# A change to a kernel

A Trainium2 kernel in raw Bass. Each change is traced through the code before it is run; then its result is given, and at the end why.

## The inputs

From the reference program:

~~~python
D_MODEL = 1024
BATCH = 1
SEQ = 2048
DEPTH = 1
DEC_BATCH = 8
DEC_SEQ = 1
PAST_LEN = 16384
PAGE_SIZE = 128
D_MIX = D_MODEL
W_A = D_MIX // 2
W_B = D_MIX - W_A
CHUNK = 128
H_A = 4
P_A = W_A // H_A
GROUP_B = 16
G_B = W_B // GROUP_B
N_STATE = 64
D_IN = 2 * W_A + W_B
N_EXPERTS = 16
N_EXPERT_GROUPS = 4
EXPERTS_PER_GROUP = N_EXPERTS // N_EXPERT_GROUPS
TOP_K = 2
D_FF_EXPERT = D_MODEL // 4
DEEPNORM_ALPHA = (2 * DEPTH) ** 0.25
DEEPNORM_BETA = (8 * DEPTH) ** -0.25
LN_EPS = 1e-5
DT_MIN = 1e-3
DT_MAX = 1e-1
kernel_name = "hymba_gmlp_s5_sharedrouter_moe_step"
~~~

The reference program's inputs, by name, type and shape:

~~~text
x_prompt: float32 [1, 2048, 1024]
x_sample: float32 [8, 1, 1024]
state_ssm_re: float32 [1, 8, 32, 64]
state_ssm_im: float32 [1, 8, 32, 64]
w_in: float32 [1, 1024, 1536]
w_out: float32 [1, 1024, 1024]
ln_v_g: float32 [1, 512]
ln_v_b: float32 [1, 512]
w_s: float32 [1, 4, 128, 128]
b_s: float32 [1, 4, 128]
ssm_a_re: float32 [1, 32, 64]
ssm_a_im: float32 [1, 32, 64]
ssm_log_dt: float32 [1, 32]
ssm_b_re: float32 [1, 32, 64, 16]
ssm_b_im: float32 [1, 32, 64, 16]
ssm_c_re: float32 [1, 32, 16, 64]
ssm_c_im: float32 [1, 32, 16, 64]
ssm_d: float32 [1, 32, 16]
w_glu: float32 [1, 32, 16, 16]
b_glu: float32 [1, 32, 16]
ln1_g: float32 [1, 1024]
ln1_b: float32 [1, 1024]
ln2_g: float32 [1, 1024]
ln2_b: float32 [1, 1024]
w_router: float32 [1024, 16]
router_bias: float32 [16]
w_gate: float32 [1, 16, 1024, 256]
w_up: float32 [1, 16, 1024, 256]
w_down: float32 [1, 16, 256, 1024]
~~~

## The kernel

This version passes the check below. Parts that the changes do not touch are left out, as marked.

~~~python
from contextlib import ExitStack, contextmanager
import concourse.bass as bass
from concourse import mybir
P = 128
F32 = mybir.dt.float32
I32 = mybir.dt.int32
F32R = mybir.dt.float32r
HIGH = -4096
PARTS = ((0, 0), (0, 1), (1, 0))
U32 = mybir.dt.uint32
ACT = mybir.ActivationFunctionType
ALU = mybir.AluOpType
# ... lines 13 to 20 left out
G, Q, N = 32, 16, 64
PAIRS = G // 2
L = 16
# ... lines 24 to 29 left out
E = 16
# ... lines 31 to 51 left out
        self.engine, self.sem, self.n, self.base = engine, sem, 0, None
# ... lines 53 to 64 left out
        self.before, self.per = self.n, per
        self.base, self.n = i * per + self.before, 0
    def leave(self, times):
        assert self.n == self.per, f"{self.n} steps an iteration, not {self.per}"
        self.base, self.n = None, self.before + times * self.per
def hybrid_step(nc, a, o):
    ctx = ExitStack()
    with ctx, nc.allow_non_contiguous_dma(reason="small parameters are laid out by state"):
        KB = 1024
        keep = Place(nc, 17408)
        def sb(name, shape, dt=F32, where=keep):
            return where(name, shape, dt)
# ... lines 77 to 80 left out
        def sems(names):
            return [phase_sem(n) for n in names.split()]
# ... lines 83 to 125 left out
        base = keep.at
# ... lines 127 to 159 left out
        with phase() as ph:
# ... lines 161 to 165 left out
            (id_zero, id_ready, w_v_in, xs_in, prm_in, b_in, c_in, d_in,
# ... lines 167 to 169 left out
             wv_high, wv_low, wv_low_dve) = sems("""id_zero id_ready w_v_in
# ... lines 171 to 176 left out
            turned = [phase_sem(f"tile_turned{i}") for i in range(4)]
# ... lines 178 to 190 left out
            wd_high, wd_low = sems("a_wd_high a_wd_low")
# ... lines 192 to 294 left out
            def _(gp):
                gp.memset(ident[:], 0.0).then_inc(id_zero, 1)
                gp.wait_ge(id_zero, 1)
                gp.affine_select(out=ident[:], in_=ident[:], compare_op=ALU.not_equal, fill=1.0, base=0,
                                 pattern=[[-1, P]], channel_multiplier=1).then_inc(id_ready, 1)
# ... lines 300 to 311 left out
                gp.affine_select(out=d_row[:], in_=d_row[:], compare_op=ALU.is_equal, fill=0.0, base=Q - P,
                                 pattern=[[0, G], [-1, Q]], channel_multiplier=1).then_inc(d_masked, 1)
# ... lines 314 to 318 left out
                def q_pair(pair, b):
                    sh = [P, L, Q]
                    lr = lag_re[:, pair, :].unsqueeze(2).broadcast_to(sh)
                    li = lag_im[:, pair, :].unsqueeze(2).broadcast_to(sh)
                    cr = c_re[:, pair, :].unsqueeze(1).broadcast_to(sh)
                    cn = c_ni[:, pair, :].unsqueeze(1).broadcast_to(sh)
# ... lines 325 to 347 left out
            def _(act):
# ... lines 349 to 388 left out
                nc.scalar.mul(c_ni[:].rearrange("p a b -> p (a b)"), pc[:, 1, :], -1.0).then_inc(c_copied, 1)
# ... lines 390 to 415 left out
            def _(dve):
# ... lines 417 to 460 left out
                v.tensor_copy(prow[:, 2, :].rearrange("p (h n) -> p h n", h=2), ldt.unsqueeze(2).broadcast_to([PAIRS, 2, N])).then_inc(prm_row, 1)
# ... lines 462 to 465 left out
                def exp(out, x, k, r, whole):
# ... lines 467 to 476 left out
                    ch(v.tensor_scalar(whole, whole, 23, None, ALU.logical_shift_left))
# ... lines 478 to 509 left out
                while have < L:
                    sh = [P, have, PAIRS]
                    br, bi = (x[:, have, :].unsqueeze(1).broadcast_to(sh) for x in (p_re, p_im))
# ... lines 513 to 543 left out
                sh = [P, PAIRS, Q]
                zr, zi = (x.unsqueeze(2).broadcast_to(sh) for x in (T[12], T[14]))
# ... lines 546 to 562 left out
                def v_pair(pair, b):
                    sh = [P, L, Q]
                    lr, li = (x[:, pair, :].unsqueeze(2).broadcast_to(sh) for x in (lv_re, lv_im))
                    br, bi = (x[:, pair, :].unsqueeze(1).broadcast_to(sh) for x in (bb_re, bb_im))
# ... lines 567 to 726 left out
        with phase() as ph:
# ... lines 728 to 763 left out
            (ws_in, row_in, col_in, smp_in, ones_set, w_turned, w_copied, w_masked, rowsum, gate_b_set, v_prod, v_gelu,
             var_set, rstd_set, v_norm, gate_prod, gated, pool_gated, gt_set, toep_in, bdch, vs_prod, vs_gelu, vs_var, vs_rstd, vs_set,
             mixa_set, vs_stored, tables_set, us_zero, us_in) = sems("""ws_in row_in col_in smp_in ones_set w_turned w_copied w_masked rowsum
# ... lines 767 to 780 left out
            wd_high, wd_low = sems("b_wd_high b_wd_low")
# ... lines 782 to 831 left out
            def _(gp):
# ... lines 833 to 836 left out
                gp.affine_select(out=wst[:], in_=wst[:], compare_op=ALU.is_ge, fill=0.0, base=0,
                                 pattern=[[0, HA], [1, P]], channel_multiplier=-1).then_inc(w_masked, 1)
# ... lines 839 to 871 left out
            def _(dve):
# ... lines 873 to 892 left out
                def table_step(n, part=0):
                    src = (unit[:, 0, :], unit[:, 1, :]) if n == 0 else (w16[:, n % 2, 0, :], w16[:, n % 2, 1, :])
                    if n >= 4:
                        have, at = 1 << (n - 4), part * TB
                        m = min(have, TB)
                        sh = [P, PAIRS, m]
                        br, bi = (x.unsqueeze(2).broadcast_to(sh) for x in src)
# ... lines 900 to 1046 left out
        with phase() as ph:
# ... lines 1048 to 1063 left out
            ts = sb("ts", [P, 4, PAIRS, NS], where=pt)
# ... lines 1065 to 1076 left out
            wd_raw, wd_lo, wd_hi = ([sb(f"c_wd_{n}{s}", [P, SUP], dt, where=Place(nc, at[s])) for s in range(CS)]
                                    for n, dt, at in (("raw", F32, raw_at), ("lo", F32R, raw_at), ("hi", F32R, high_at)))
            turns_at = base + 16 * KB
            wg_raw, wg_lo, wg_hi = ([sb(f"g_wd_{n}{s}", [P, SUP], dt, where=Place(nc, turns_at + (2 * s + k) * piece)) for s in range(GUNITS)]
                                    for n, dt, k in (("raw", F32, 0), ("lo", F32R, 0), ("hi", F32R, 1)))
# ... lines 1082 to 1088 left out
            (wg_in, wg_set, col_in, s_prod, t_prod, y_prod, s_read, w_rot, scanned, w_back, yb_dve, h_set,  y_gelu, y_turned, yb_set,
             glu_prod, glu_sig, glu_set, cdch, h0_in, h0_turned, h0_set, hs_set, ys_prod, ys_set, ys_gelu, ys_turned,
             ys_copied, gs_prod, gs_sig, mix_set, st_turned, st_copied, fin_set, fin_turned,
             fin_copied, v_zero, w_out_in, wo_high, wo_low) = sems("""wg_in wg_set c_col_in s_prod t_prod y_prod s_read w_rot scanned w_back yb_dve h_set
# ... lines 1093 to 1096 left out
            wd_high, wd_low, wg_ld, wg_high, wg_low = sems("c_wd_high c_wd_low g_wd_in g_wd_high g_wd_low")
# ... lines 1098 to 1132 left out
            def _(gp):
# ... lines 1134 to 1138 left out
                gp.tensor_copy(wbd, wglu[:].unsqueeze(2).broadcast_to([P, FT, 8, Q])).then_inc(wg_set, 1)
                gp.wait_ge(wg_set, 1)
                gp.affine_select(out=wbd, in_=wbd, compare_op=ALU.is_ge, fill=0.0, base=0,
                                 pattern=[[0, FT], [-Q, 8], [0, Q]], channel_multiplier=1).then_inc(wg_set, 1)
                gp.wait_ge(wg_set, 2)
                gp.affine_select(out=wbd, in_=wbd, compare_op=ALU.is_ge, fill=0.0, base=Q - 1,
                                 pattern=[[0, FT], [Q, 8], [0, Q]], channel_multiplier=-1).then_inc(wg_set, 1)
# ... lines 1146 to 1161 left out
            def _(act):
# ... lines 1163 to 1186 left out
                def gate(n):
# ... lines 1188 to 1190 left out
                    nc.scalar.activation(sg[:, n % SG, :], pgl[n % 3], ACT.Sigmoid, bias=bglu[:, n // 4:n // 4 + 1]).then_inc(glu_sig, 1)
# ... lines 1192 to 1202 left out
                for f in range(FT):
                    nc.scalar.activation(yts[:, 1, f, :], pst[1][:, 0, 64 + f * NS:64 + (f + 1) * NS], ACT.Sigmoid,
                                         bias=bglu[:, f:f + 1]).then_inc(gs_sig, 1)
# ... lines 1206 to 1218 left out
            def _(dve):
# ... lines 1220 to 1241 left out
                sh = [P, PAIRS, NS]
                lam_re, lam_im = (x[:, 1, :].unsqueeze(2).broadcast_to(sh) for x in (p_re, p_im))
                was_re, was_im = (ptr[1][:, r, :].rearrange("p (c s) -> p c s", s=NS) for r in range(2))
                def carried_products():
                    dve.wait_ge(h0_turned, 1)
                    for k, (x, y) in enumerate([(lam_re, was_re), (lam_im, was_im), (lam_re, was_im), (lam_im, was_re)]):
                        v.tensor_tensor(ts[:, k], x, y, ALU.mult).then_inc(h0_set, 1)
                def carried_sums():
                    dve.wait_ge(h0_set, 4)
                    ch.mark(v.tensor_tensor(ts[:, 0], ts[:, 0], ts[:, 1], ALU.subtract))
                    ch.mark(v.tensor_tensor(ts[:, 2], ts[:, 2], ts[:, 3], ALU.add))
# ... lines 1253 to 1257 left out
                for p in range(PAIRS):
# ... lines 1259 to 1266 left out
                    decay = r16[:, p:p + 1].broadcast_to([P, K])
# ... lines 1268 to 1287 left out
                v.tensor_tensor(h0[:, 0], ts[:, 0], bus[:, 0], ALU.add).then_inc(hs_set, 1)
                v.tensor_tensor(h0[:, 1], ts[:, 2], bus[:, 1], ALU.add).then_inc(hs_set, 1)
# ... lines 1290 to 1441 left out
                pe.wait_ge(st_copied, 1)
                for _ in range(12):
                    t.matmul(pst[0][:, 0, 0:P], ident[:], ident[:], start=True, stop=True)
        TILES = CH + 1
        BIG = 1e30
        ROWS = SEQ + NS
        NT = (2 * ROWS + E * (P - 1)) // P
        GS = 4
        NT += -NT % GS
        late = Place(nc, base + 153 * KB)
        scores = sb("scores", [P, TILES, E], where=late)
        GU = 2 * KD * FF
        QG = GU // 4
# ... lines 1455 to 1462 stand in the diff
        ones2, less = sb("ones2", [P, P], F32R, where=late_ones), sb("less", [2, 1], where=late_ones)
        assert late_ones.at <= base
        CHOICES = {6: (0, 4), 10: (4, 4), 13: (8, 3)}
        LAST = sum(n for _, n in CHOICES.values())
        comb = sb("comb", [P, TILES, E], where=steady)
        cum = sb("cum", [P, LAST + 1, E], F32R, where=steady)
        ones_f = sb("ones_f", [P, P], where=Place(nc, late.at))
        assert steady.at <= mixs_at + 2 * WA * 4
        with phase() as ph:
            pt = Place(nc, base)
            z = sb("z", [P, 2, D], where=pt)
            x1 = sb("x1", [P, 2, D], where=pt)
            ax1 = sb("ax1", [P, 2, D], where=pt)
# ... lines 1476 to 1504 left out
            late_d = Place(nc, late.at + P * 4)
# ... lines 1506 to 1511 left out
            (row_in, wr_in, half_set, mix_high, mix_low, o_prod, z_set, var_set, rstd_set, x1_set, ax1_set, x1_turned, x1t_act,
             x1t_dve, r_prod, r_set, sc_zero, ddch, rb_in, sel_set, consts, wo_high, wo_low, rq_prod, rq_set, fold_set, chosen, comb_set, dgch) = sems("""row1_in wr_in half_set mix_high mix_low o_prod z_set var1_set
             rstd1_set x1_set ax1_set x1_turned x1t_act x1t_dve r_prod r_set sc_zero ddch
             rb_in sel_set consts wo_high wo_low rq_prod rq_set fold_set chosen comb_set dgch""")
# ... lines 1516 to 1518 left out
            wd_high, wd_low = sems("d_wd_high d_wd_low")
# ... lines 1520 to 1537 left out
            def combine(gp, ch, lo, n):
                at = slice(lo, lo + n)
                for k, one in enumerate((oh1, oh2)):
                    ch.mark(gp.tensor_tensor(part_k[:, k, 0:n], one[:, at, :], gate_k[:, k, at].unsqueeze(2).broadcast_to([P, n, E]), ALU.mult))
# ... lines 1542 to 1550 left out
            def _(sp):
# ... lines 1552 to 1587 left out
                for p in range(2, CH + 1):
# ... lines 1589 to 1596 left out
                    if p - 2 in CHOICES:
                        lo, n = CHOICES[p - 2]
                        sp.wait_ge(comb_set, list(CHOICES).index(p - 2) + 1)
                        sp.dma_start(x1_dram[lo * P:(lo + n) * P, D:].rearrange("(t p) e -> p t e", p=P),
                                     comb[:, lo:lo + n, :]).then_inc(comb_stored, 16)
# ... lines 1602 to 1609 left out
            def _(gp):
# ... lines 1611 to 1629 left out
                gp.affine_select(out=live[:], in_=live[:], compare_op=ALU.is_ge, fill=0.0, base=NS - 1,
                                 pattern=[[0, 1]], channel_multiplier=-1).then_inc(sel_set, 1)
                io = dict(allow_small_or_imprecise_dtypes=True)
                gp.dma_start(rb[:], bass.AP(tensor=a["router_bias"].tensor, offset=0, ap=[[0, P], [1, E]])).then_inc(rb_in, 16)
                gp.iota(w4[:], [[-1, EG]], base=EG, channel_multiplier=0, **io).then_inc(sel_set, 1)
                gp.iota(w16_[:], [[-1, E]], base=E, channel_multiplier=0, **io).then_inc(sel_set, 1)
                for part in (oh1, oh2, gate_k):
                    gp.memset(part[:], 0.0).then_inc(sel_set, 1)
                gp.wait_ge(sel_set, 6)
                gp.tensor_copy(msk[:, 0:TILES], oh1[:]).then_inc(sel_set, 1)
                gp.tensor_copy(msk[:, TILES:], oh1[:, 0:1]).then_inc(sel_set, 1)
                gp.tensor_copy(cum[:, 0:1], oh1[:, 0:1]).then_inc(sel_set, 1)
                gp.memset(neg_half[:], -0.5).then_inc(half_set, 1)
                gp.wait_ge(half_set, 1)
                low(2, 0)
                root(0, 0, NS)
                low(3, 1)
                root(1, 1)
# ... lines 1648 to 1654 stand in the diff
                gp.memset(ones_e[:], 1.0).then_inc(consts, 1)
                gp.iota(less[:], [[0, 1]], base=0, channel_multiplier=-1, **io).then_inc(consts, 1)
                gp.wait_ge(consts, 9)
                gp.tensor_copy(ones2[:], ones_f[:]).then_inc(consts, 1)
                gp.wait_ge(consts, 10)
                gp.affine_select(out=ones_f[:], in_=ones_f[:], compare_op=ALU.is_gt, fill=0.0, base=0,
                                 pattern=[[1, P]], channel_multiplier=-1).then_inc(consts, 1)
                gp.wait_ge(consts, 11)
                gp.tensor_copy(below[:], ones_f[:]).then_inc(consts, 1)
                ch = Chain(gp, dgch)
                gp.wait_ge(sel_set, 9)
                def count(step):
                    lo, n = CHOICES[step]
                    gp.wait_ge(chosen, list(CHOICES).index(step) + 1)
                    combine(gp, ch, lo, n).then_inc(comb_set, 1)
                    for t in range(lo, lo + n):
                        ch(gp.tensor_tensor(cum[:, t + 1], cum[:, t].bitcast(F32), msk[:, t].bitcast(F32), ALU.add))
                for p in range(2, CH - 2):
                    low(p + 2, p % 2)
                    root(p, p % 2)
                    if p - 2 in CHOICES:
                        count(p - 2)
                low(CH, 0)
                root(CH - 2, 0)
# ... lines 1679 to 1682 left out
            def _(act):
# ... lines 1684 to 1688 left out
                def tile(c, b, half, n=P):
# ... lines 1690 to 1692 left out
                    nc.scalar.mul(ax1[0:n, b, :], x1[0:n, b, :], ALPHA).then_inc(ax1_set, 1)
# ... lines 1694 to 1747 left out
            def _(dve):
                v = nc.vector
                ch = Chain(dve, ddch)
                def select(lo, n, have, sample=False, rows=P):
                    dve.wait_ge(r_set, have)
                    tt, ts, stt, rd = v.tensor_tensor, v.tensor_scalar, v.scalar_tensor_tensor, v.tensor_reduce
                    at = bass.ds(lo, n)
# ... lines 1755 to 1761 left out
                    ch(tt(bi, sc, rb[0:rows].unsqueeze(1).broadcast_to(full), ALU.add))
                    q4 = bi.rearrange("p t (g e) -> p t g e", e=EG)
                    ch.mark(tt(p6[:, :, :, 0:3], q4[:, :, :, 0:3], q4[:, :, :, 1:4], ALU.add))
                    ch.mark(tt(p6[:, :, :, 3:5], q4[:, :, :, 0:2], q4[:, :, :, 2:4], ALU.add))
                    ch.mark(tt(p6[:, :, :, 5:6], q4[:, :, :, 0:1], q4[:, :, :, 3:4], ALU.add))
                    ch.settle()
                    ch(rd(gs, p6, axis=AX, op=ALU.max))
                    def first_max(x, weight, mid, out, k):
                        sh = [rows, n, k]
                        ch(rd(red, x, axis=AX, op=ALU.max))
                        ch(tt(mid, x, red.unsqueeze(2).broadcast_to(sh), ALU.is_equal))
                        ch(tt(mid, mid, weight[0:rows].unsqueeze(1).broadcast_to(sh), ALU.mult))
                        ch(rd(red, mid, axis=AX, op=ALU.max))
                        ch(tt(out, mid, red.unsqueeze(2).broadcast_to(sh), ALU.is_equal))
                    first_max(gs, w4, gq, gq, EG)
                    ch(ts(gq, gq, BIG, -BIG, ALU.mult, ALU.add))
                    m4 = m1.rearrange("p t (g e) -> p t g e", e=EG)
                    ch(tt(m4, q4, gq.unsqueeze(3).broadcast_to(by_group), ALU.add))
                    first_max(m1, w16_, mid, o1, E)
                    ch(stt(m1, o1, -2 * BIG, m1, ALU.mult, ALU.add))
                    first_max(m1, w16_, mid, o2, E)
                    for one, s in ((o1, s1), (o2, s2)):
                        ch(tt(mid, one, sc, ALU.mult))
                        ch(rd(s, mid, axis=AX, op=ALU.add))
                    ch(tt(red, s1, s2, ALU.add))
                    ch(v.reciprocal(red, red))
                    ch.mark(tt(g0, s1, red, ALU.mult))
                    ch.mark(tt(g1, s2, red, ALU.mult))
                    if sample:
                        ch.settle()
                        for one in (oh1, oh2):
                            ch.mark(ts(one[:, CH, :], one[:, CH, :], live[:, 0:1], None, ALU.mult))
                        ch(ts(gate_k[:, :, CH], gate_k[:, :, CH], live[:, 0:1], None, ALU.mult))
                    ch(tt(ms, o1, o2, ALU.add))
# ... lines 1796 to 1832 left out
                        v.tensor_tensor(low_of(t), raw_of(t), high_of(t).bitcast(F32), ALU.subtract).then_inc(wd_low, 1)
                dve.wait_ge(row_in, 32)
                residual(0, 0, 0, NS)
                norm(0, 0, True, 0, NS)
                residual(1, 1, 0)
                dve.wait_ge(wg_stored, GUNITS * 32)
                turn(0, 0, True, NS)
                norm(1, 1, True, 0)
                for c in range(2, CH):
                    residual(c, c % 2, c // 2)
                    turn(c - 1, 1 - c % 2, c == 2)
                    norm(c, c % 2, False, c // 2)
                    units(c - 2)
                    if c == 4:
                        dve.wait_ge(sel_set, 9)
                        dve.wait_ge(rb_in, 16)
                        dve.wait_ge(consts, 12)
                        ch(v.tensor_scalar(i128[:], i128[:], 0.5, None, ALU.mult))
                    if c in CHOICES:
                        select(*CHOICES[c], c - 1)
                residual(CH, 0, CH // 2)
                norm(CH, 0, False, CH // 2)
                turn(CH, 0)
                select(CH + 1 - SEL, SEL, CH + 1, True)
            @block.tensor
            def _(pe):
                t = nc.tensor
                def out(c, b, first, n=P, halves=(0, 1)):
                    pe.wait_ge(mix_low, c * 2 + 2)
                    if not first:
                        pe.wait_ge(z_set, c * 2 - 2)
                    for m in halves:
                        for k in range(KD):
# ... lines 1866 to 1926 left out
                gather_parts(CH - 1, False)
                pe.wait_ge(z_set, CH * 2)
                for _ in range(12):
                    t.matmul(po[1][0][:, 0:P], ident[:], ident[:], start=True, stop=True)
                turn(CH, 0, False)
                route(CH, 0, False)
                gather_parts(CH, False)
        with phase() as ph:
            pt = Place(nc, base)
            def tmp(name, shape, dt=F32):
                return sb(name, shape, dt, where=pt)
            pos, mine = tmp("pos", [P, TILES, E]), tmp("mine", [P, 2, TILES, E])
            red, rowf, tilef = (tmp(n, [P, 2, TILES]) for n in ("red", "rowf", "tilef"))
# ... lines 1940 to 1948 stand in the diff
            g_idx, s_idx = sb("g_idx", [P, NT], U32, where=late), sb("s_idx", [P, NT], U32, where=late)
            small = Place(nc, base + 51 * KB + 512)
            tab = sb("tab", [P, 6, NT], I32, where=small)
            tab_r = sb("tab_r", [P, 2], I32, where=small)
            assert small.at <= base + 53 * KB
            tab_e = sb("tab_e", [P, E], I32, where=late)
            spare, nothing = sb("spare_e", [P, 1], where=late), sb("nothing", [P, 1], where=late)
            gi, si = sb("gi", [P, GS], U32, where=late), sb("si", [P, 2], U32, where=late)
            pt = Place(nc, base)
            xh, xl = sb("xg_high", [P, 2, KD, P], F32R, where=pt), sb("xg_low", [P, 2, KD, P], F32R, where=pt)
            yo = sb("yo", [P, 2, D], where=pt)
            sl = sb("sl", [P, 2, FF], where=pt)
            hh = sb("hh", [P, 2, FF], where=pt)
# ... lines 1962 to 1971 left out
            var2, rstd2 = sb("var2", [P, TILES], where=rows), sb("rstd2", [P, TILES], where=rows)
# ... lines 1973 to 1990 left out
            diag = sb("diag", [P, 2, P], where=rows)
            assert rows.at <= zi_at + EARLY * D * 4
            b_both = sb("b_both", [2, D], where=Place(nc, zi_at + 3 * D * 4))
            assert rows.at <= zi_at + 3 * D * 4
            def row_of(c):
                return zi_early[0:tokens(c), c, :] if c < EARLY else zi[0:tokens(c), c, :]
            pg = [ph.enter_context(nc.psum_tensor(f"p_gu{i}", [P, 2, FF], F32)) for i in range(2)]
            pt_xx = ph.enter_context(nc.psum_tensor("p_xt", [P, 2, 4, P], F32))
            pt_x = [pt_xx[:, h] for h in range(2)]
            pt_h = ph.enter_context(nc.psum_tensor("p_ht", [P, 2, P], F32))
            pd = [ph.enter_context(nc.psum_tensor(f"p_d{i}", [P, SUP], F32)) for i in range(2)]
            p_ls = ph.enter_context(nc.psum_tensor("p_list", [P, NT], F32))
# ... lines 2003 to 2012 stand in the diff
            added = [phase_sem(f"added{i}") for i in range(2)]
            BY_ACT = 9
            ORDER = [CH, *range(CH)]
            KINDS = "NPNQNQNQNQNQNQNQP"
            LIFTED = [n for n in range(TILES) if KINDS[n] in "PQ"]
            AHEAD = [n for n in range(TILES) if KINDS[n] in "SQ"]
            assert len(KINDS) == TILES
            def shifts(n):
                return sum(k in "NS" for k in KINDS[:n + 1])
            def lifts(n):
                return sum(k in "PQ" for k in KINDS[:n + 1])
            def by_act(n):
# ... lines 2025 to 2033 left out
            def _(sp):
# ... lines 2035 to 2049 left out
                sp.wait_ge(comb_set, 1)
                sp.dma_start(x1_dram[LAST * P:SEQ, D:].rearrange("(t p) e -> p t e", p=P), comb[:, LAST:CH, :]).then_inc(comb_in, 16)
                sp.dma_start(x1_dram[SEQ:, D:], comb[0:NS, CH, :]).then_inc(comb_in, 16)
# ... lines 2053 to 2064 left out
                sp.wait_ge(te_set, 1)
# ... lines 2066 to 2078 left out
                sp.wait_ge(te_set, 3)
                real = [sp.value_load(tab_r[0:1, n:n + 1], min_val=16, max_val=NT * 8) for n in range(2)]
# ... lines 2081 to 2089 left out
                for n, c in enumerate(ORDER):
                    if KINDS[n] in "PQ":
                        sp.wait_ge(lifted, 2 * lifts(n))
                    else:
                        sp.wait_ge(shifted, shifts(n))
                    if c == CH:
                        sp.dma_start(o["y_sample"][:, 0, :], row_of(c)).then_inc(y_stored, 16)
                    else:
                        sp.dma_start(o["y_prompt"][0, c * P:(c + 1) * P, :], row_of(c)).then_inc(y_stored, 16)
                sp.wait_ge(y_stored, TILES * 16)
            @block.gpsimd
            def _(gp):
                gp.memset(nothing[:], 0.0).then_inc(nothing_set, 1)
                gp.wait_ge(nothing_set, 1)
# ... lines 2104 to 2113 left out
                def add(i, b, first):
                    if first:
                        gp.wait_ge(lists_set, 2)
                    else:
                        gp.wait_ge(added[b], (i - b) * 8)
                    gp.tensor_copy(si[:, b:b + 1], s_idx[:, bass.ds(i, 1)]).then_inc(si_set, 1)
# ... lines 2120 to 2125 left out
                combine(gp, Chain(gp, egch), LAST, SEL).then_inc(comb_set, 1)
                gp.wait_ge(comb_in, 32)
                gp.wait_ge(lists_set, 1)
# ... lines 2129 to 2143 left out
                def spread(n):
                    m = lifts(n)
                    if m > 2:
                        gp.wait_ge(lift_prod, m - 2)
                    gp.tensor_tensor(diag[:, m % 2, :], ident[:], rstd2[:, n:n + 1].broadcast_to([P, P]), ALU.mult).then_inc(diag_set, 1)
# ... lines 2149 to 2151 left out
                for i, (n, cs) in enumerate(PAIRED):
                    w = len(cs)
                    gp.wait_ge(var_set, n + w)
                    gp.tensor_tensor(rstd2[:, n:n + w], var2[:, n:n + w], half2[:, 0:w], ALU.pow).then_inc(rstd_set, 1)
# ... lines 2156 to 2169 left out
            def _(dve):
                v = nc.vector
                ch = Chain(dve, edch)
                tt, ts, stt, rd = v.tensor_tensor, v.tensor_scalar, v.scalar_tensor_tensor, v.tensor_reduce
                dve.wait_ge(cnt_prod, 1)
# ... lines 2175 to 2178 left out
                ch(ts(nt[:].rearrange(by_rank, g=EG), cnt, HALF_TILE, 1.0 / P, ALU.add, ALU.mult))
                ch(ts(nt[:], nt[:], ROUND, None, ALU.add))
                ch(ts(nt[:], nt[:], -ROUND, 1.0, ALU.add, ALU.max))
                ch(v.tensor_tensor_scan(te[:], ones_e[:], nt[:], 0.0, ALU.mult, ALU.add))
                ch(stt(first[:].rearrange("p (g j) -> p j g", g=EG), te[:].rearrange(by_rank, g=EG), -HALF_TILE / P,
                       nt[:].rearrange(by_rank, g=EG), ALU.add, ALU.subtract))
                ch(stt(pos[:], first[:].unsqueeze(1).broadcast_to([P, TILES, E]), float(P), pre, ALU.mult, ALU.add))
                ch(tt(mine[:], oh12[:], pos[:].unsqueeze(1).broadcast_to([P, 2, TILES, E]), ALU.mult))
                ch(rd(red[:], mine[:], axis=AX, op=ALU.add))
                ch(ts(tilef[:], red[:], 1.0 / P, ROUND, ALU.mult, ALU.add))
                ch(ts(tilef[:], tilef[:], -ROUND, None, ALU.add))
                stt(rowf[:], tilef[:], -float(P), red[:], ALU.mult, ALU.add).then_inc(rowf_set, 1)
                st_ = [P, TILES, NT]
# ... lines 2192 to 2200 stand in the diff
                rd(of_tile[:, 1:2], past[:], axis=AX, op=ALU.max).then_inc(tile_set, 1)
# ... lines 2202 to 2208 stand in the diff
                ch(ts(tix[:], tix_row, float(E - 1), None, ALU.min))
                ch(ts(tab[0:1, 1, :], tix[:], 1.0, None, ALU.add))
                ch(ts(tab[0:1, 0, :], tab[0:1, 1, :], 1, None, ALU.bitwise_and))
                ch(v.tensor_copy(tsl[:], tab[0:1, 0, :]))
# ... lines 2213 to 2226 stand in the diff
                        dve.wait_ge(xt_hi, i * 2 + h + 1)
                        low = tt(xl[:, b, part, :], pt_x[h], xh[:, b, part, :].bitcast(F32), ALU.subtract)
                    low.then_inc(xt_lo, 1)
                def prep(i, slot, cs):
                    for c in cs:
                        at = slice(c * QG, (c + 1) * QG)
                        dve.wait_ge(hi_set, i * 4 + 4 + c + 1)
                        low = tt(wgu[:, slot, 1, at], raw[:, slot, at], wgu[:, slot, 0, at].bitcast(F32), ALU.subtract)
                        low.then_inc(prep_done if c == 3 else low_set, 1)
                def hidden(i, b, first, at):
                    dve.wait_ge(silu_set, i + 1)
                    if not first:
                        dve.wait_ge(h_turned, i - 1)
                    v.scalar_tensor_tensor(hh[:, b, :], pg[b][:, 1, :], xg_all[:, bass.ds(at, 1)], sl[:, b, :], ALU.mult,
                                           ALU.mult).then_inc(h_set, 1)
                def tail(i, b, first):
                    dve.wait_ge(ht_high, i + 1)
                    tt(ht[1][:, b], pt_h[:, :, :], ht[0][:, b].bitcast(F32), ALU.subtract).then_inc(ht_set, 1)
# ... lines 2245 to 2249 left out
                def step(i, b, begun=2, last=False):
                    if not last:
                        slot = dve.value_load(tab[0:1, 2, bass.ds(i, 1)], min_val=0, max_val=1)
                    at = dve.value_load(tab[0:1, 5, bass.ds(i, 1)], min_val=D, max_val=GS * XW - 1)
                    if not last:
                        prep(i, slot, range(1))
                    if begun:
                        result(i - 2, b, begun == 1)
                    if not last:
                        prep(i, slot, range(1, 3))
                    if begun or b:
                        tail(i - 1, 1 - b, False)
                    if not last:
                        prep(i, slot, range(3, 4))
# ... lines 2264 to 2271 stand in the diff
                    for b in range(2):
                        step(i * 2 + b, b)
                for b in range(2):
                    step(NT - 2 + b, b, last=b == 1)
                result(NT - 2, 0, False)
                tail(NT - 1, 1, False)
                dve.wait_ge(b_split, 1)
                stt(b_parts[:], b_high[:].bitcast(F32), less[:, 0:1], b_both[:], ALU.mult, ALU.add).then_inc(b_split, 1)
                result(NT - 1, 1, False)
                fin = Chain(dve, fdch)
                def stats(n):
                    c = ORDER[n]
                    r, row = tokens(c), row_of(c)
                    if n in AHEAD:
                        dve.wait_ge(ssq_set, by_act(n))
                        ts(var2[0:r, n:n + 1], ssq2[0:r, n:n + 1], 1.0 / D, EPS, ALU.mult, ALU.add).then_inc(var_set, 1)
# ... lines 2288 to 2294 left out
                    ts(var2[0:r, n:n + 1], ag2[0:r, n, 1:2], EPS, None, ALU.add).then_inc(var_set, 1)
                def centre(n):
# ... lines 2297 to 2299 left out
                    if n in AHEAD:
                        stt(row, row, low2[0:r, n:n + 1], g, ALU.add, ALU.mult).then_inc(centred, 1)
                    else:
                        stt(row, row, ag2[0:r, n, 0:1], g, ALU.subtract, ALU.mult).then_inc(centred, 1)
# ... lines 2304 to 2311 left out
            def _(act):
# ... lines 2313 to 2320 left out
                def quarter(i, slot, c):
                    at = slice(c * QG, (c + 1) * QG)
                    if c < 3:
                        act.wait_ge(low_set, i * 3 + c + 1)
# ... lines 2325 to 2336 left out
                def hidden_high(i, b, first):
# ... lines 2338 to 2340 left out
                    nc.scalar.copy(ht[0][:, b], pt_h[:, :, :]).then_inc(ht_high, 1)
# ... lines 2342 to 2349 left out
                            quarter(i, slot, c)
                    if begun or b:
                        hidden_high(i - 1, 1 - b, not begun or begun == 1 and b == 0)
                    if not last:
                        quarter(i, slot, 3)
                    act.wait_ge(gu_prod, i + 1)
                    if begun:
                        act.wait_ge(h_set, i - 1)
                    nc.scalar.activation(sl[:, b, :], pg[b][:, 0, :], ACT.Silu).then_inc(silu_set, 1)
                    if not last:
                        turn_b(i + 1, 1 - b)
                def result(i, b, first):
                    act.wait_ge(d_prod, i + 2)
# ... lines 2363 to 2381 stand in the diff
                with act.Fori(2, NT // 2 - 1) as i:
                    for b in range(2):
                        step(i * 2 + b, b)
                for b in range(2):
                    step(NT - 2 + b, b, last=b == 1)
                result(NT - 2, 0, False)
                hidden_high(NT - 1, 1, False)
                act.wait_ge(xt_lo, NT)
                act.wait_ge(row2_in, 48)
                nc.scalar.copy(b_high[:], b_both[:]).then_inc(b_split, 1)
                for h in range(2):
                    nc.scalar.copy(pt_x[h].rearrange("p k n -> p (k n)"), g2_row[:, h * SUP:(h + 1) * SUP]).then_inc(g_set, 1)
                result(NT - 1, 1, False)
                def act_stats(n):
# ... lines 2396 to 2398 left out
                    nc.scalar.activation(junk[0:r, :], row, ACT.Copy, accum_out=sum2[0:r, n:n + 1]).then_inc(mean_set, 1)
                    act.wait_ge(mean_set, 2 * m - 1)
                    nc.scalar.mul(low2[0:r, n:n + 1], sum2[0:r, n:n + 1], -1.0 / D).then_inc(mean_set, 1)
                    act.wait_ge(mean_set, 2 * m)
                    nc.scalar.activation(junk[0:r, :], row, ACT.Square, bias=low2[0:r, n:n + 1],
                                         accum_out=ssq2[0:r, n:n + 1]).then_inc(ssq_set, 1)
                    act.wait_ge(ssq_set, m)
                def scale(n):
# ... lines 2407 to 2409 left out
                    nc.scalar.mul(row, row, rstd2[0:r, n:n + 1]).then_inc(scaled, 1)
                def lift(n):
                    m, row = lifts(n), row_of(ORDER[n])
                    act.wait_ge(lift_prod, m)
                    for h, part in enumerate(lift_rows(m)):
                        nc.scalar.copy(row[:, h * SUP:(h + 1) * SUP], part).then_inc(lifted, 1)
                for n in AHEAD[:2]:
                    act_stats(n)
                for n, cs in PAIRED:
                    for m in range(n, n + len(cs)):
                        if m not in LIFTED:
                            scale(m)
# ... lines 2422 to 2431 left out
            def _(pe):
                t = nc.tensor
                pe.sem_inc(d_prod, 1)
                flat = msk[:].rearrange("p t e -> p (t e)")
                t.matmul(pd[0][:, 0:(TILES + 1) * E], below[:], flat, start=True, stop=False)
                t.matmul(pd[0][:, 0:LAST * E], ones2[:], cum[:, 0:LAST].rearrange("p t e -> p (t e)"), start=False, stop=False)
                rest = pd[0][:, 0:(TILES + 1) * E].rearrange("p (t e) -> p t e", e=E)
                n = TILES + 1 - LAST
                t.matmul(rest[:, LAST:], ones2[:], cum[:, LAST:LAST + 1].broadcast_to([P, n, E]), start=False, stop=False)
                for c in range(LAST, TILES):
                    n = TILES - c
                    mm = t.matmul(rest[:, c + 1:], ones2[:], msk[:, c:c + 1].broadcast_to([P, n, E]), start=False, stop=(c == TILES - 1))
                mm.then_inc(cnt_prod, 1)
                def idle_products(n):
                    for _ in range(n):
                        mm = t.matmul(pt_h[:, 0, :], ident[:], ident[:], start=True, stop=True)
# ... lines 2448 to 2466 stand in the diff
                        pe.wait_ge(xt_lo, i)
                    for k in range(KD):
                        mm = t.transpose(pt_x[k // 4][:, k % 4, :], xg[:, b, k:D:KD], ident[:])
                    mm.then_inc(x_turned, 1)
                def gate_up(i, b, first, between):
                    slot = pe.value_load(tab[0:1, 0, bass.ds(i, 1)], min_val=0, max_val=1)
                    ready = pe.value_load(tab[0:1, 3, bass.ds(i, 1)], min_val=1, max_val=NT + 1)
                    pe.wait_ge(prep_done, ready)
                    pe.wait_ge(xt_lo, i + 1)
                    if not first:
                        pe.wait_ge(h_set, i - 1)
                    w = [wgu[:, slot, h, :].rearrange("p (m k f) -> p k m f", m=2, k=KD) for h in range(2)]
                    for k in range(KD):
# ... lines 2480 to 2502 left out
                        for k in range(2):
                            for x, h in PARTS:
                                mm = t.matmul(pd[m][:, :], ht[x][:, b, k, :], w[h][:, k, m * SUP:(m + 1) * SUP],
                                              start=(k == 0 and x + h == 0), stop=(k == 1 and x == 1))
                    mm.then_inc(d_prod, 1)
                def step(i, g, start=False, last=False):
                    b, begun = g % 2, not (start and g == 0)
                    gate_up(i, b, start and g < 2, (lambda: turn_hidden(i - 1, 1 - b, start and g < 2)) if begun else None)
                    if not last:
                        turn(i + 1, (g + 1) % GS, False)
                    if begun:
                        down(i - 1, 1 - b, start and g < 2)
# ... lines 2515 to 2520 stand in the diff
                    for g in range(GS):
                        step(i * GS + g, g)
                for g in range(GS):
                    step(NT - GS + g, g, last=(g == GS - 1))
                turn_hidden(NT - 1, 1, False)
                down(NT - 1, 1, False)
                pe.wait_ge(b_split, 2)
                pe.wait_ge(yo_act, NT)
                pe.wait_ge(yo_dve, NT)
                pe.wait_ge(h_set, NT)
                for m, n in enumerate(LIFTED, 1):
                    if m > 2:
                        pe.wait_ge(lifted, 2 * (m - 2))
                    for h, part in enumerate(lift_rows(m)):
                        t.matmul(part, ones2[0:2, :], b_parts[:, h * SUP:(h + 1) * SUP], start=True, stop=False)
                    pe.wait_ge(diag_set, m)
# ... lines 2537 to 2539 left out
                    mm.then_inc(lift_prod, 1)
# ... lines 2541 to 2556 left out
~~~

## The check

Each version is built for the chip and then run in the instruction-level simulator with its race detector on. The run must end, and the outputs must be finite and agree with the reference within bounds. A version can fail by a data race, a semaphore race, a deadlock, NaN or inf, wrong values, a read of memory that it has not written, or a refusal by the build. The simulator fills memory that was never written with NaN and refuses most reads of bytes that still belong to an earlier tile.

## Change 1, to the kernel above

~~~diff
--- before.py
+++ after.py
@@ -1455,8 +1455,6 @@
         steady = Place(nc, mixs_at)
         i48, i128 = sb("i48", [P, NT], where=steady), sb("i128", [P, P], where=steady)
         id1, xslot = sb("id1", [P, TILES], where=steady), sb("xslot", [1, NT], where=steady)
-        minus_id = sb("minus_id", [P, TILES], where=steady)
-        ROW_ACT = 14
         padrow, ones_e = sb("padrow", [P, NT], where=steady), sb("ones_e", [P, E], where=steady)
         below = sb("below", [P, P], F32R, where=steady)
         late_ones = Place(nc, base - P * 4 - 32)
@@ -1648,7 +1646,6 @@
                 gp.iota(i48[:], [[1, NT]], base=0, channel_multiplier=0, **io).then_inc(consts, 1)
                 gp.iota(i128[:], [[2, P]], base=1 - P, channel_multiplier=0, **io).then_inc(consts, 1)
                 gp.iota(id1[:], [[P, TILES]], base=1, channel_multiplier=1, **io).then_inc(consts, 1)
-                gp.iota(minus_id[:], [[-P, TILES]], base=-1, channel_multiplier=-1, **io).then_inc(consts, 1)
                 gp.iota(padrow[:], [[0, NT // 2], [P, 2]], base=ROWS + 1, channel_multiplier=1, **io).then_inc(consts, 1)
                 gp.iota(xslot[:], [[0, NT // GS], [XW, GS]], base=D, channel_multiplier=0, **io).then_inc(consts, 1)
                 gp.memset(ones_f[:], 1.0).then_inc(consts, 1)
@@ -1940,9 +1937,9 @@
             first = tmp("first", [P, E])
             nt, te = tmp("nt", [P, E]), sb("te", [P, E], where=late)
             past, of_tile, tix, tsl = tmp("past", [P, E]), tmp("of_tile", [P, 2]), tmp("tix", [1, NT]), tmp("tsl", [1, NT])
-            lst, pad = tmp("lst", [P, NT]), tmp("pad", [P, NT])
+            lst, pad = sb("lst", [P, NT], where=late), sb("pad", [P, NT], where=late)
             hot = tmp("hot", [P, 2, TILES, NT], F32R)
-            apart = tmp("apart", [P, 2, P])
+            ROW_PARTS = ((0, 9), (9, TILES))
             warm = tmp("warm", [P, 1])
             assert pt.at <= base + 35 * KB, pt.at - base
             rowhot = sb("rowhot", [P, 2, TILES, P], F32R, where=Place(nc, base + 35 * KB))
@@ -2003,10 +2000,10 @@
             (nothing_set, cnt_prod, tables_set, hot_set, list_prod, lists_set, raw_ready, wd_ready, hi_set, prep_done,
              edch, gi_set, si_set, x_turned, xt_hi, xt_lo, gu_prod, silu_set, h_set, h_turned, ht_set, d_prod, yo_act,
              yo_dve, te_set, row2_in, half_set, var_set, rstd_set, g_set, centred, scaled, shifted, y_stored,
-             tile_set, tile_turned, diag_set, lift_prod, lifted, b_split, mean_set, ssq_set, fdch, spun, ht_high, low_set, row_set, rowf_set, row_act, apart_set, comb_set, comb_in, egch) = sems("""nothing_set cnt_prod tables_set2 hot_set list_prod
+             tile_set, tile_turned, diag_set, lift_prod, lifted, b_split, mean_set, ssq_set, fdch, spun, ht_high, low_set, lst_set, row_set, rowf_set, hot_ids, comb_set, comb_in, egch) = sems("""nothing_set cnt_prod tables_set2 hot_set list_prod
              lists_set raw_ready wd_ready w_high_set prep_done edch gi_set si_set xg_turned xg_act xg_dve gu_prod silu_set hh_set h_turned
              ht_set d_prod yo_act yo_dve te_set row2_in half2_set var2_set rstd2_set g_set centred scaled shifted
-             y_stored tile_set tile_turned diag_set lift_prod lifted b_split mean_set ssq_set fdch spun ht_high w_low_set row_set rowf_set row_act apart_set comb_set2 comb_in egch""")
+             y_stored tile_set tile_turned diag_set lift_prod lifted b_split mean_set ssq_set fdch spun ht_high w_low_set lst_set row_set rowf_set hot_ids comb_set2 comb_in egch""")
             acc_in = [phase_sem(f"acc_in{c}") for c in range(TILES)]
             gu_in = [phase_sem(f"gu_in{i}") for i in range(2)]
             wd_in = [phase_sem(f"wd_in{i}") for i in range(2)]
@@ -2192,9 +2189,12 @@
                 for k in range(2):
                     tt(hot[:, k], i48[:].unsqueeze(1).broadcast_to(st_), tilef[:, k, :].unsqueeze(2).broadcast_to(st_),
                        ALU.is_equal).then_inc(hot_set, 1)
-                    dve.wait_ge(rowf_set, 1)
-                    for c in range(k * ROW_ACT, TILES):
-                        ts(rowhot[:, k, c], i128[:], rowf[:, k, c:c + 1], id1[:, c:c + 1], ALU.is_equal, ALU.mult).then_inc(row_set, 1)
+                dve.wait_ge(rowf_set, 1)
+                for k in range(2):
+                    for lo, hi in ROW_PARTS:
+                        sh = [P, hi - lo, P]
+                        tt(rowhot[:, k, lo:hi], i128[:].unsqueeze(1).broadcast_to(sh),
+                           rowf[:, k, lo:hi].unsqueeze(2).broadcast_to(sh), ALU.is_equal).then_inc(row_set, 1)
                 ch(ts(past[:], te[:], id1[:, 0:1], None, ALU.is_lt))
                 rd(of_tile[:, 0:1], past[:], axis=AX, op=ALU.add).then_inc(tile_set, 1)
                 ch(tt(past[:], past[:], te[:], ALU.mult))
@@ -2202,7 +2202,7 @@
                 ts(tab_e[:], te[:], 1.0, None, ALU.add).then_inc(te_set, 1)
                 dve.wait_ge(list_prod, 1)
                 ts(g_idx[:], p_ls[:, :], -1.0, 0.0, ALU.add, ALU.max).then_inc(lists_set, 1)
-                ch(ts(lst[:], p_ls[:, :], -1.0, None, ALU.add))
+                ts(lst[:], p_ls[:, :], -1.0, None, ALU.add).then_inc(lst_set, 1)
                 dve.wait_ge(tile_turned, 1)
                 tix_row, tfl_row = (pg[1][0:1, k, 0:NT] for k in range(2))
                 ch(ts(tab[0:1, 3, :], tfl_row, 1.0, None, ALU.add))
@@ -2213,14 +2213,6 @@
                 ch(ts(tab[0:1, 2, :], tsl[:], -1.0, 1.0, ALU.mult, ALU.add))
                 ch(tt(tab[0:1, 5, :], tix[:], xslot[:], ALU.add))
                 ts(tab[0:1, 4, :], tix[:], 2.0, float(E), ALU.add, ALU.min).then_inc(te_set, 1)
-                ch(stt(pad[:], lst[:], 0.0, padrow[:], ALU.is_lt, ALU.mult))
-                ch(tt(pad[:], lst[:], pad[:], ALU.add))
-                v.tensor_copy(s_idx[:], pad[:]).then_inc(lists_set, 1)
-                for n in range(2):
-                    ch(ts(tab_r[:, n:n + 1], te[:, E - 1:E], 1.0 - n, None, ALU.add))
-                ch(ts(tab_r[:], tab_r[:], 1, None, ALU.logical_shift_right))
-                ch(ts(tab_r[:], tab_r[:], 4, None, ALU.logical_shift_left))
-                v.memset(var2[:], 1.0).then_inc(te_set, 1)
                 def turn(i, b):
                     for h in range(2):
                         part = slice(h * 4, h * 4 + 4)
@@ -2264,8 +2256,19 @@
                     hidden(i, b, not begun, at)
                     if not last:
                         turn(i + 1, 1 - b)
+                def add_rows():
+                    dve.wait_ge(lst_set, 1)
+                    ch(stt(pad[:], lst[:], 0.0, padrow[:], ALU.is_lt, ALU.mult))
+                    ch(tt(pad[:], lst[:], pad[:], ALU.add))
+                    v.tensor_copy(s_idx[:], pad[:]).then_inc(lists_set, 1)
+                    for n in range(2):
+                        ch(ts(tab_r[:, n:n + 1], te[:, E - 1:E], 1.0 - n, None, ALU.add))
+                    ch(ts(tab_r[:], tab_r[:], 1, None, ALU.logical_shift_right))
+                    ch(ts(tab_r[:], tab_r[:], 4, None, ALU.logical_shift_left))
+                    v.memset(var2[:], 1.0).then_inc(te_set, 1)
                 prep(-1, 1, range(4))
                 turn(0, 0)
+                add_rows()
                 for i in range(4):
                     step(i, i % 2, i // 2)
                 with dve.Fori(2, NT // 2 - 1) as i:
@@ -2363,19 +2366,14 @@
                     if not first:
                         act.wait_ge(added[b], (i - b) * 8)
                     nc.scalar.copy(yo[:, b, 0:SUP], pd[0][:, :]).then_inc(yo_act, 1)
-                act.wait_ge(rowf_set, 1)
-                for c in range(ROW_ACT):
-                    if c >= 2:
-                        act.wait_ge(row_act, c - 1)
-                    nc.scalar.activation(apart[:, c % 2, :], i128[:], ACT.Square, bias=rowf[:, 1, c:c + 1], scale=-1.0).then_inc(apart_set, 1)
-                    act.wait_ge(apart_set, c + 1)
-                    nc.scalar.activation(rowhot[:, 1, c], apart[:, c % 2, :], ACT.Relu, bias=id1[:, c:c + 1],
-                                         scale=minus_id[:, c:c + 1]).then_inc(row_act, 1)
+                act.wait_ge(hot_set, 2)
+                for c in range(TILES):
+                    nc.scalar.mul(hot[:, :, c, :], hot[:, :, c, :].bitcast(F32), id1[:, c:c + 1]).then_inc(hot_ids, 1)
                 act.wait_ge(raw_ready, 1)
                 high(1)
                 nc.scalar.activation(warm[:], id1[:, 0:1], ACT.Silu)
                 act.wait_ge(te_set, 2)
-                act.wait_ge(lists_set, 2)
+                act.wait_ge(lists_set, 1)
                 turn_b(0, 0)
                 for i in range(4):
                     step(i, i % 2, i // 2)
@@ -2448,19 +2446,16 @@
                     mm.then_inc(spun, 1)
                 idle_products(18)
                 for k in range(2):
-                    pe.wait_ge(hot_set, k + 1)
                     for c in range(TILES):
-                        if k and c < ROW_ACT:
-                            pe.wait_ge(row_act, c + 1)
-                        else:
-                            pe.wait_ge(row_set, k * (TILES - ROW_ACT) + c + 1)
+                        pe.wait_ge(hot_ids, c + 1)
+                        pe.wait_ge(row_set, 2 * k + (c >= ROW_PARTS[1][0]) + 1)
                         mm = t.matmul(p_ls[:, :], rowhot[:, k, c], hot[:, k, c], start=(k + c == 0), stop=(k == 1 and c == TILES - 1))
                 mm.then_inc(list_prod, 1)
                 pe.wait_ge(tile_set, 2)
                 for k in range(2):
                     mm = t.transpose(pg[1][0:1, k, 0:P], of_tile[:, k:k + 1], ident[:])
                 mm.then_inc(tile_turned, 1)
-                idle_products(26)
+                idle_products(24)
                 def turn(i, b, first):
                     pe.wait_ge(xg_in[b], (i - b) * (16 // GS) + 16)
                     if not first:
@@ -2515,6 +2510,7 @@
                 pe.wait_ge(spun, 2)
                 pe.wait_ge(te_set, 2)
                 turn(0, 0, True)
+                idle_products(7)
                 for g in range(GS):
                     step(g, g, start=True)
                 with pe.Fori(1, NT // GS - 1) as i:
~~~

### Trace

1. Hunks in order.
 - 1455: drops the buffer `minus_id` from `steady` and the constant `ROW_ACT`.
 - 1648: drops one gpsimd `iota`, which carried a `.then_inc(consts, 1)`.
 - 1940: `lst` and `pad` move from `pt` to `late`; `apart` goes; `ROW_PARTS` is new.
 - 2003: semaphores `row_act, apart_set` go; `lst_set, hot_ids` come, in both lists.
 - 2192: `rowhot` is built by four `tt` calls instead of per-tile `ts`, without the `id1` factor.
 - 2202: the write of `lst` increments `lst_set` instead of going through the chain.
 - 2213 and 2264: the `s_idx`, `tab_r`, `var2` block moves into `add_rows()`, after `turn(0, 0)`.
 - 2363: ACT multiplies `hot` in place by `id1`; its `lists_set` wait drops from 2 to 1.
 - 2448 and 2515: PE waits on `hot_ids` and `row_set`; idle products become 24, plus 7 later.

2. `consts`, counted on gpsimd. Lines 1648 to 1654 of the old code are all in the hunk: `i48` 1, `i128` 2, `id1` 3, `minus_id` 4, `padrow` 5, `xslot` 6, `ones_f` 7. Then the kept lines follow: `gp.memset(ones_e[:], 1.0).then_inc(consts, 1)` 8, and `gp.iota(less[:], ...)` 9. The next line is `gp.wait_ge(consts, 9)`, met exactly. After it `ones2` gives 10, the `affine_select` 11 and `below` 12, matching `gp.wait_ge(consts, 10)`, `gp.wait_ge(consts, 11)` and `dve.wait_ge(consts, 12)`.
 After the change: `i48` 1, `i128` 2, `id1` 3, `padrow` 4, `xslot` 5, `ones_f` 6, `ones_e` 7, `less` 8. The wait for 9 stands next on the same queue.

3. Are the waits lowered somewhere else in the diff? The hunk headers answer. After the second hunk the offset is -2 - 1 = -3, and the third hunk begins at -1940,+1937, also -3. No text between old lines 1655 and 1939 differs, so 9, 10, 11 and 12 all stay.

4. Could another increment supply the ninth? All later increments of `consts` printed (`ones2`, `ones_f` select, `below`) sit behind the wait on the same gpsimd program. The left-out lines 1611 to 1629 run earlier on gpsimd and cannot be read. However, the old thresholds equal the printed counts at all four waits, 9, 10, 11, 12. A hidden extra increment would have made each old wait one too low; `wait_ge(consts, 9)` would then not have covered `less`, and `wait_ge(consts, 10)` would not have covered the `ones2` copy before `ones_f` is overwritten by the select. The passing code fits no hidden increment. `consts` is made by `sems` in this phase, so nothing from an earlier phase is printed as feeding it.

5. Consequence. Gpsimd stops at `gp.wait_ge(consts, 9)` with the value 8. The later `low(p + 2, p % 2)`, `root(p, p % 2)` and `count` calls behind it never run. DVE at c == 4 reaches `dve.wait_ge(consts, 12)` at the latest and also never leaves, because 12 needs the three blocked increments. That is a hang on every schedule, in the phase before any of the rewritten list code.

6. Are the other changes sound, briefly? Who writes `hot` and `rowhot` before PE reads? DVE writes `hot[:, k]` with `hot_set` to 2, and ACT waits `act.wait_ge(hot_set, 2)`, then scales each of 17 tiles and increments `hot_ids`. PE waits `hot_ids` at c + 1: 1 for c = 0, 9 for c = 8, 17 for c = 16. In the k = 1 pass those waits are already met.

7. `row_set`: DVE makes four increments, (k=0, 0:9) 1, (k=0, 9:17) 2, (k=1, 0:9) 3, (k=1, 9:17) 4. PE asks 1 at k=0 c=0, 2 at c=9, 3 at k=1 c=0, 4 at k=1 c=16. Each matches its part. The value is a one-hot row times `id1` in `hot` instead of in `rowhot`; the product summed into `p_ls` is the same number. Ids reach about 2056. Operands are SBUF on ACT, which is legal.

8. Space. NT = (2·2056 + 16·127)//128 = 48, a multiple of GS, taking NS as 8. `lst` and `pad` add 2·192 bytes to `late` and free that much in `pt`, along with 1024 bytes of `apart`. `steady` shrinks by 68 bytes before padding. The end of the `late` area is not printed, so its sum cannot be formed; growth is small.

9. Does the move of `lst`/`pad` matter? `turn(0, 0)` writes `xl`, placed at `base`, over the old `pt` temporaries; `add_rows` reads `lst`, `te`, `padrow` afterwards. `lst` and `te` are in `late` and `padrow` in `steady`, so `xl` does not reach them. `dve.wait_ge(lst_set, 1)` orders the read of `lst`.

10. `rowhot` spans base + 35 KB for 17408 bytes, to base + 52 KB, and `tab` starts at base + 51.5 KB. The `tab` writes still stand behind `dve.wait_ge(list_prod, 1)`, which follows the last read of `rowhot`. `lists_set` reaches 2 in `add_rows`, before gpsimd `add`; `te_set` gets its third increment there too, and `sp` waits for 3. ACT's lowered wait needs only `g_idx` and the `p_ls` products; it reads neither `s_idx` nor `pad` in printed lines. `spun` reaches 3 with the third idle call and `pe.wait_ge(spun, 2)` was met by the first two.

11. Weighing. The later phase shows nothing certain against it, and it is never reached. The missing `consts` increment is certain on every schedule: 8 against a wait of 9 on the queue that would have to supply more. The forecast is a deadlock, met first in the router phase on gpsimd, with DVE stuck behind it at `dve.wait_ge(consts, 12)`.

Verdict before the run: it deadlocks (chance of passing: 3 in 100).

### Result

The version deadlocked.

~~~text
DeadlockException: Deadlock detected!
simulate(): machine quiescent with 9 timeline(s) still parked — deadlock:
  Core 0: PL waits for an instruction of its own.
  The program has branches, so an instruction said to be still to come may never run.
  Core 0: PL is stuck at I-6557 (TensorCopy, kernel.py:1655): consts (Sem130) is 8 and must be >= 9. PL I-6557 (TensorCopy, kernel.py:1655) would add 1, but PL is stuck at it; 2 more instructions would add to it.
  Core 0: DVE is stuck at I-7036 (TensorScalarPtr, kernel.py:1815): rstd1_set (Sem118) is 2 and must be >= 3. PL I-6568 (TensorTensor, kernel.py:1617) would add 1, but comes 6 instructions after I-6557, where PL is stuck; 14 more instructions would add to it.
  Core 0: ACT is stuck at I-6719 (EventSemaphore, just before kernel.py:1690): x1_set (Sem119) is 2 and must be >= 3. DVE I-7036 (TensorScalarPtr, kernel.py:1815) would add 1, but DVE is stuck at it; 14 more instructions would add to it.
  Core 0: PE is stuck at I-7902 (EventSemaphore, just before kernel.py:1874): x1_set (Sem119) is 2 and must be >= 3. DVE I-7036 (TensorScalarPtr, kernel.py:1815) would add 1, but DVE is stuck at it; 14 more instructions would add to it.
  Core 0: SP is stuck at I-6271 (EventSemaphore, just before kernel.py:1579): x1_set (Sem119) is 2 and must be >= 3. DVE I-7036 (TensorScalarPtr, kernel.py:1815) would add 1, but
~~~

## Trying a fix

Step 2 found it: removing the `minus_id` iota leaves `consts` at 8, the message's value, before PL's wait for 9 at I-6557. DVE stops earlier, at `rstd1_set`. All four thresholds must drop by one. The message is cut within SP's line.

~~~diff
--- before.py
+++ after.py
@@ -1652,10 +1652,10 @@
                 gp.memset(ones_e[:], 1.0).then_inc(consts, 1)
                 gp.iota(less[:], [[0, 1]], base=0, channel_multiplier=-1, **io).then_inc(consts, 1)
+                gp.wait_ge(consts, 8)
+                gp.tensor_copy(ones2[:], ones_f[:]).then_inc(consts, 1)
                 gp.wait_ge(consts, 9)
-                gp.tensor_copy(ones2[:], ones_f[:]).then_inc(consts, 1)
-                gp.wait_ge(consts, 10)
                 gp.affine_select(out=ones_f[:], in_=ones_f[:], compare_op=ALU.is_gt, fill=0.0, base=0,
                                  pattern=[[1, P]], channel_multiplier=-1).then_inc(consts, 1)
-                gp.wait_ge(consts, 11)
+                gp.wait_ge(consts, 10)
                 gp.tensor_copy(below[:], ones_f[:]).then_inc(consts, 1)
                 ch = Chain(gp, dgch)
@@ -1844,5 +1844,5 @@
                         dve.wait_ge(sel_set, 9)
                         dve.wait_ge(rb_in, 16)
-                        dve.wait_ge(consts, 12)
+                        dve.wait_ge(consts, 11)
                         ch(v.tensor_scalar(i128[:], i128[:], 0.5, None, ALU.mult))
                     if c in CHOICES:
~~~

`less` brings `consts` to 8, then `ones2`, the select and `below` make 9, 10 and 11, so each lowered wait still covers its producers. The last phase now runs for the first time: its printed counts of `hot_ids`, `row_set`, `lst_set` and `te_set` agree. A remaining risk is a left-out wait on `consts`. A pass is likely. Chance of passing: 88 in 100.

The patched version passed the check.

The pass confirms the recount: `consts` reaches 8 before the first wait and 11 in all. The patch cures the fault. Each lowered wait covers the same kept producers as before the change, so it adds no order and gives up no part of the change. The list-building hunks in the last phase now ran, but no run tested one of them alone, and the patched version was not run on a chip.

## Why change 1 failed

The rule that decides the case comes from the code and the message: a wait for at least a count needs increments that add up to that count and do not lie behind the wait itself. Before the change the increment of `minus_id` was the one that made up the count. The Trainium skill's page on debugging hangs names unsatisfiable semaphore waits as a cause of hangs, so a chip would hang as well (not run).

The trace in hindsight. The forecast was right, by the right cause. Step 2 decided it; step 3 showed from the hunk headers that no threshold moved.

Step 11 is false in "with DVE stuck behind it at `dve.wait_ge(consts, 12)`": DVE stopped before that line. Step 5's "at the latest" allowed for this, but missed that even the three blocked increments would reach only 11.

Step 9 is false in "`xl`, placed at `base`": `xh` is there and `xl` follows it.

Step 4 argued about left-out lines; the message's value, 8, settles that. Step 8 took NS as 8, whose definition is not printed. Steps 6 to 10 concern a phase that the failing run never reached; the patched version ran it and passed, which bears out their finding of no fault there, though not each reason given.

To carry over. When a change removes an instruction that carries a `then_inc`, recount every later absolute threshold on that semaphore, on all engines, against the increments that remain and do not lie behind the wait.
